# A change to a kernel

A Trainium2 kernel in Tile. Each change is traced through the code before it is run; then its result is given, and at the end why.

## The inputs

From the reference program:

~~~python
D_MODEL = 1024
BATCH = 1
SEQ = 256
DEPTH = 2
N_MIXERS = 2
N_LAYERS_A = (DEPTH + 1) // 2
N_LAYERS_B = DEPTH // 2
D_FF = 2752
FFN_HALF = 0.5
ROPE_THETA = 500000.0
ROT_FRAC = 4
Q_BLOCK = 128
EPS = 1e-6
N_MOD = 9
A_HEADS = 16
A_HEAD_DIM = 64
A_KV_DIM = 64
IDX_HEADS = 8
IDX_DIM = 64
TOPK_MAX = 256
A_Q = A_HEADS * A_HEAD_DIM
A_IN = A_Q + 2 * A_KV_DIM + IDX_HEADS * IDX_DIM + IDX_DIM + IDX_HEADS
B_HEADS = 8
B_HEAD_DIM = 64
B_V_DIM = 2 * B_HEAD_DIM
B_QK = 2 * B_HEADS * B_HEAD_DIM
B_IN = 2 * B_QK + B_HEADS * B_V_DIM
kernel_name = "hybrid_dsa_diffattn_macaron_adaln"
_drawn_inputs = setup_inputs
def setup_inputs(seed: int = 0) -> dict:
    key = jax.random.key(seed)
    ks = jax.random.split(key, 18)
    f32 = jnp.float32
    def nrm(k, shape, fan_in, scale=1.0):
        return jax.random.normal(k, shape, f32) * (scale * fan_in ** -0.5)
    x = jax.random.normal(ks[0], (BATCH, SEQ, D_MODEL), f32)
    c = jax.random.normal(ks[1], (BATCH, D_MODEL), f32)
    offsets = jax.random.randint(ks[2], (BATCH, 1), 0, 1024, dtype=jnp.int32)
    positions = offsets + jnp.arange(SEQ, dtype=jnp.int32)[None, :]
    return {
        "x": x,
        "c": c,
        "positions": positions,
        "ada_w": nrm(ks[3], (DEPTH, D_MODEL, N_MOD * D_MODEL), D_MODEL, 0.5),
        "ada_b": 0.02 * jax.random.normal(ks[4], (DEPTH, N_MOD * D_MODEL), f32),
        "pre_norm": 1.0 + 0.05 * jax.random.normal(ks[5], (DEPTH, 3, D_MODEL), f32),
        "post_norm": 1.0 + 0.05 * jax.random.normal(ks[6], (DEPTH, 3, D_MODEL), f32),
        "ffn_w_gate": nrm(ks[7], (DEPTH, 2, D_MODEL, D_FF), D_MODEL),
        "ffn_w_up": nrm(ks[8], (DEPTH, 2, D_MODEL, D_FF), D_MODEL),
        "ffn_w_down": nrm(ks[9], (DEPTH, 2, D_FF, D_MODEL), D_FF),
        "dsa_w_in": nrm(ks[10], (N_LAYERS_A, D_MODEL, A_IN), D_MODEL),
        "dsa_w_out": nrm(ks[11], (N_LAYERS_A, A_HEADS * A_KV_DIM, D_MODEL), A_HEADS * A_KV_DIM),
        "diff_w_in": nrm(ks[12], (N_LAYERS_B, D_MODEL, B_IN), D_MODEL),
        "diff_w_out": nrm(ks[13], (N_LAYERS_B, B_HEADS * B_V_DIM, D_MODEL), B_HEADS * B_V_DIM),
        "diff_lambda": 0.1 * jax.random.normal(ks[14], (N_LAYERS_B, 4, B_HEAD_DIM), f32),
        "diff_subln": 1.0 + 0.05 * jax.random.normal(ks[15], (N_LAYERS_B, B_V_DIM), f32),
    }
def setup_inputs(seed=0):
    import zlib
    import numpy as np
    out = dict(_drawn_inputs(seed))
    spreads = {}
    factors = {}
    for name, (base, spread) in spreads.items():
        noise = np.random.default_rng([zlib.crc32(name.encode()), seed]).standard_normal(out[name].shape)
        drawn = base * np.exp(spread * noise) if base else spread * noise
        out[name] = __import__('jax').numpy.asarray(drawn.astype(out[name].dtype))
    for name, factor in factors.items():
        out[name] = (out[name] * factor).astype(out[name].dtype)
    return out
~~~

## The kernel

This version passes the check below. Parts that the changes do not touch are left out, as marked.

~~~python
import math
from contextlib import ExitStack
import concourse.bass as bass
import concourse.tile as tile
from concourse import mybir
from concourse._compat import with_exitstack
F32 = mybir.dt.float32
F32R = mybir.dt.float32r
I32 = mybir.dt.int32
AF = mybir.ActivationFunctionType
OP = mybir.AluOpType
AX = mybir.AxisListType
PSUM = bass.MemoryType.PSUM
D = 1024
DFF = 2752
EPS = 1e-6
EPS_COL = 0.032
INV_FREQ = [500000.0 ** (-i / 16.0) for i in range(0, 16, 2)]
NEG = -1e30
LAM_INIT = 0.8 - 0.6 * math.exp(-0.3 * 1)
HALF = 480
JOINT = [[960, 512], [1472, 512], [1984, 512], [2496, 256]]
LAG = 5
WBUFS = 7
RAWBUFS = 5
URGENT = 300
LAGX = 2
LAGN = 3
FDEL = [1, 3]
SETUP = [54, 60]
APRI = 0
TPRI = [200, 200]
BGSTART = [29, 2, 0, 0, 0, 4]
BGEND = [2, 2, 6, 5, 6, 0]
PEJ = [3, 2, 2, 3]
PIECES = [(i * 256, 256) for i in range(4)]
BIGBUFS = 11
MODBUFS = 5
BGCUM = [20, 24, 40, 55, 60, 64]
def bcast_rows(ap, n):
    return bass.AP(tensor=ap.tensor, offset=ap.offset, ap=[[0, 128], [1, n]])
@with_exitstack
def trunk(ctx, tc, x, c, positions, ada_w, ada_b, pre_norm, post_norm, ffn_w_gate, ffn_w_up,
          ffn_w_down, dsa_w_in, dsa_w_out, diff_w_in, diff_w_out, diff_lambda, diff_subln, out):
    nc = tc.nc
    consts = ctx.enter_context(tc.tile_pool(name="consts", bufs=1))
    wpool = ctx.enter_context(tc.tile_pool(name="wpool", bufs=WBUFS))
    rawp = ctx.enter_context(tc.tile_pool(name="rawp", bufs=RAWBUFS))
    actp = ctx.enter_context(tc.tile_pool(name="actp", bufs=1))
    tmpp = ctx.enter_context(tc.tile_pool(name="tmpp", bufs=4))
    small = ctx.enter_context(tc.tile_pool(name="small", bufs=2))
    psum = ctx.enter_context(tc.tile_pool(name="psum", bufs=1, space=PSUM))
    def urgent():
        return tc.high_priority(offset=URGENT)
    def tmp(name, shape=(128, 1024), dt=F32):
        return tmpp.tile(list(shape), dt, name=name, tag="tmp")
    def big(name, shape, dt=F32):
        return actp.tile(list(shape), dt, name=name, tag="big", bufs=BIGBUFS)
    def acc_tile(name):
        return psum.tile([128, 2, 512], F32, name=name, tag="acc", bufs=2)
    def tr_tile(name):
        return psum.tile([128, 4, 128], F32, name=name, tag="tr", bufs=2)
    def s_tile(name):
        return psum.tile([128, 4, 128], F32, name=name, tag="sc", bufs=2)
    def half(hf):
        return slice(hf * 512, (hf + 1) * 512)
    def flat(t):
        return t.rearrange("p a b -> p (a b)")
    HT = consts.tile([128, 2, 2, 8, 128], F32R, name="HT")
    crow = consts.tile([128, 8], F32, name="crow")
    nc.sync.dma_start(crow, c.rearrange("o (p j) -> (o p) j", j=8))
    X = []
    for t in range(2):
        xt = consts.tile([128, D + 2], F32, name=f"x{t}")
        nc.vector.memset(xt[:, D:D + 2], EPS_COL)
        X.append(xt)
    epsc = consts.tile([128, 1], F32, name="epsc")
    nc.vector.memset(epsc, EPS)
    jp = tmp("jp", (128, 128), I32)
    nc.gpsimd.iota(jp, pattern=[[1, 128]], base=0, channel_multiplier=-1)
    ident = consts.tile([128, 128], F32, name="ident")
    nc.vector.tensor_scalar(ident, jp, 0.0, None, op0=OP.is_equal)
    negc = consts.tile([128, 256], F32, name="negc")
    nc.vector.memset(negc[:, 0:128], 0.0)
    nc.vector.tensor_scalar(negc[:, 128:256], jp, 0.0, -NEG, op0=OP.is_gt, op1=OP.mult)
    ones = consts.tile([128, 128], F32, name="ones")
    nc.vector.memset(ones, 1.0)
    onesr = consts.tile([128, 128], F32R, name="onesr")
    nc.vector.tensor_copy(onesr, ones)
    mhalf = consts.tile([128, 8], F32, name="mhalf")
    nc.vector.memset(mhalf, -0.5)
    scond = consts.tile([128, 8], F32, name="scond")
    nc.scalar.activation(scond, crow, AF.Silu)
    cos2 = consts.tile([128, 2, 16], F32, name="cos2")
    sin2 = consts.tile([128, 2, 16], F32, name="sin2")
    lamneg = consts.tile([128, 1], F32, name="lamneg")
    sublnc = consts.tile([128, 1], F32, name="sublnc")
    def setup_rope():
        pi = small.tile([128, 2], I32, name="pi", bufs=1)
        nc.sync.dma_start(pi, positions.rearrange("o (t p) -> p (o t)", p=128))
        pf = small.tile([128, 2], F32, name="pf", bufs=1)
        nc.vector.tensor_copy(pf, pi)
        invf = small.tile([128, 8], F32, name="invf", bufs=1)
        for i in range(8):
            nc.vector.memset(invf[:, i:i + 1], INV_FREQ[i])
        ang = small.tile([128, 2, 8], F32, name="ang", bufs=1)
        for t in range(2):
            nc.vector.tensor_scalar(ang[:, t, :], invf, pf[:, t:t + 1], None, op0=OP.mult)
        kk = small.tile([128, 2, 8], F32, name="kk", bufs=1)
        magic = 12582912.0
        nc.vector.tensor_scalar(kk, ang, 1.0 / (2 * math.pi), magic, op0=OP.mult, op1=OP.add)
        nc.vector.tensor_scalar(kk, kk, magic, None, op0=OP.subtract)
        c1 = 6.28125
        c2 = math.floor((2 * math.pi - c1) * 2 ** 19) / 2 ** 19
        c3 = 2 * math.pi - c1 - c2
        for cc in (c1, c2, c3):
            nc.vector.scalar_tensor_tensor(ang, kk, -cc, ang, op0=OP.mult, op1=OP.add)
        nc.vector.tensor_scalar(ang, ang, math.pi, -math.pi, op0=OP.min, op1=OP.max)
        an = small.tile([128, 2, 8], F32, name="an", bufs=1)
# ... lines 120 to 126 left out
    def setup_diff():
        lb = small.tile([128, 4, 64], F32, name="lb", bufs=1)
        nc.sync.dma_start(lb.rearrange("p a b -> p (a b)"), bcast_rows(diff_lambda, 256))
        pr = small.tile([128, 2, 64], F32, name="lpr", bufs=1)
        nc.vector.tensor_tensor(pr, lb[:, 0:4:2, :], lb[:, 1:4:2, :], op=OP.mult)
        sm = small.tile([128, 2], F32, name="lsm", bufs=1)
        nc.vector.tensor_reduce(sm, pr, AX.X, OP.add)
        nc.scalar.activation(sm, sm, AF.Exp)
        nc.vector.tensor_tensor(lamneg, sm[:, 1:2], sm[:, 0:1], op=OP.subtract)
        nc.vector.tensor_scalar(lamneg, lamneg, -LAM_INIT, None, op0=OP.add)
        nc.sync.dma_start(sublnc, diff_subln.rearrange("o d -> d o"))
        nc.vector.tensor_scalar(sublnc, sublnc, 1.0 - LAM_INIT, None, op0=OP.mult)
    blocks = []
    block_of = []
    def add_matrix(w, k_tot, c0, n, r0=0):
        for k0 in range(0, k_tot, 256):
            rows = min(256, k_tot - k0)
            for j in range((rows + 127) // 128):
                block_of.append((len(blocks), j))
            blocks.append((w, r0 + k0, rows, c0, n, False))
    def add_joint(w, c0, n):
        rows = 128 * 1024 // n
        for k0 in range(0, D, rows):
            block_of.append((len(blocks), 0))
            blocks.append((w, k0, rows, c0, n, True))
    def add_ffn(l, s):
        gate, up, down = ffn_w_gate[l, s], ffn_w_up[l, s], ffn_w_down[l, s]
        if (l, s) == (0, 0):
            for k0 in range(0, D, 256):
                b = len(blocks)
                block_of.extend([(b, 0), (b + 1, 0), (b, 1), (b + 1, 1)])
                blocks.append((gate, k0, 256, 0, 2 * HALF, False))
                blocks.append((up, k0, 256, 0, HALF, False))
            add_matrix(up, D, HALF, HALF)
        else:
            add_matrix(gate, D, 0, 2 * HALF)
            add_matrix(up, D, 0, 2 * HALF)
        for c0, n in JOINT:
            add_joint(gate, c0, n)
            add_joint(up, c0, n)
        add_matrix(down, 2 * HALF, 0, D)
        add_matrix(down, DFF - 2 * HALF, 0, D, r0=2 * HALF)
# ... lines 169 to 179 left out
    W = {}
    def halves_of(raw, hl):
        nc.scalar.copy(hl[0], raw)
        nc.vector.tensor_tensor(hl[1], raw, hl[0].bitcast(F32), op=OP.subtract)
    def make_block(b):
        w, k0, rows, c0, n, joint = blocks[b]
        src = w[k0:k0 + rows, c0:c0 + n]
        if joint:
            raw = rawp.tile([128, rows // 128, n], F32, name="raw", tag="raw")
            nc.sync.dma_start(raw, src.rearrange("(j p) n -> p j n", p=128))
            hl = wpool.tile([128, 2, rows // 128, n], F32R, name="wj", tag="whl")
            halves_of(raw, (hl[:, 0], hl[:, 1]))
            return [hl]
        raw = rawp.tile([128, 2, 1024], F32, name="raw", tag="raw")
        full = rows // 128
        rest = rows - full * 128
        nc.sync.dma_start(raw[:, 0:full, 0:n], src[0:full * 128].rearrange("(j p) n -> p j n", p=128))
        if rest:
            for p in (0, 64):
                nc.sync.dma_start(raw[p:p + 64, full, 0:n], src[full * 128:rows])
        made = []
        for j in range(full + (1 if rest else 0)):
            r = 128 if j < full else rest
            hl = wpool.tile([128, 2, 1024], F32R, name="whl", tag="whl")
            nc.scalar.copy(hl[:, 0, 0:n], raw[:, j, 0:n])
            nc.vector.tensor_tensor(hl[0:r, 1, 0:n], raw[0:r, j, 0:n], hl[0:r, 0, 0:n].bitcast(F32), op=OP.subtract)
            made.append(hl)
        return made
    def weight(i):
        b, j = block_of[i]
        if b not in W:
            W[b] = make_block(b)
        return W[b][j]
    pos = [0, 0]
    def mm(t, acc, a_hl, k, halves, first, last, rows=128):
        w = weight(pos[t])
        pos[t] += 1
        hi = a_hl[0:rows, 0, k, :]
        lo = a_hl[:, 1, k, :]
        seq = []
        if rows == 128:
            steps = ((hi, 0, 128), (hi, 1, 128), (lo, 0, 128))
        else:
            steps = ((a_hl[:, 0, k, :], 0, 128), (hi, 1, rows))
        for lhs, part, r in steps:
            c0 = 0
            for hf, n in enumerate(halves):
                seq.append((hf, lhs, w[0:r, part, c0:c0 + n], n))
                c0 += n
        if last:
            seq.sort(key=lambda m: m[0])
        seen = set()
        for i, (hf, lhs, rhs, n) in enumerate(seq):
            nc.tensor.matmul(acc[:, hf, 0:n], lhs, rhs, start=(first and hf not in seen),
                             stop=(last and i % 3 == 2))
            seen.add(hf)
    def mm_joint(acc, k0, n, first, last):
        w = weight(pos[0])
        pos[0] += 1
        pos[1] += 1
        kt = 1024 // n
        nb = n // 128
        a = acc.rearrange("p a (b m) -> p (a b) m", m=256)
        for j in range(kt):
            for b in range(nb):
                for i, (wp, hp) in enumerate(((0, 0), (0, 1), (1, 0))):
                    nc.tensor.matmul(a[:, b, :], w[:, wp, j, b * 128:(b + 1) * 128], HT[:, :, hp, k0 + j, :],
                                     start=(first and j == 0 and i == 0 and b % 2 == 0),
                                     stop=(last and j == kt - 1 and i == 2), skip_group_check=True)
    MOD = {}
    def mod_tile(n, name):
        MOD.setdefault(n, {})[name] = t = consts.tile([128, D], F32, name=name, tag="mod", bufs=MODBUFS)
        return t
    def ada_items(n, part):
        l, s = divmod(n, 3)
        c0 = (3 * s + part) * D
        box = {}
        def begin():
            box["a"] = a = mod_tile(n, ("sh", "g", "pg")[part])
            nc.gpsimd.memset(a, 0.0)
            nc.sync.dma_start(a[0:1, :], ada_b[l:l + 1, c0:c0 + 1024])
        def go(i):
            raw = rawp.tile([128, 2, 1024], F32, name="araw", tag="raw")
            nc.sync.dma_start(raw, ada_w[l, :, c0:c0 + 1024].rearrange("(p j) n -> p j n", j=8)[:, 2 * i:2 * i + 2, :])
            a = box["a"]
            with tc.high_priority(offset=APRI):
                for j in range(2):
                    nc.vector.scalar_tensor_tensor(a, raw[:, j, :], scond[:, 2 * i + j:2 * i + j + 1], a,
                                                   op0=OP.mult, op1=OP.add)
        def end():
            a = box["a"]
            hl = rawp.tile([128, 2, 1024], F32R, name="ahl", tag="raw")
            if part:
                pb = tmp("pnb")
                nc.sync.dma_start(pb, bcast_rows((post_norm if part == 2 else pre_norm)[l, s], D))
            nc.scalar.copy(hl[:, 0, :], a)
            nc.vector.tensor_tensor(hl[:, 1, :], a, hl[:, 0, :].bitcast(F32), op=OP.subtract)
            m = a
            for hf in range(2):
                sl = half(hf)
                ps = tr_tile("ps_m")
                nc.tensor.matmul(flat(ps), onesr, hl[:, 0, sl], start=True, stop=False)
                nc.tensor.matmul(flat(ps), onesr, hl[:, 1, sl], start=False, stop=True)
                if part == 0:
                    nc.scalar.copy(m[:, sl], flat(ps))
                elif part == 1:
                    nc.vector.scalar_tensor_tensor(m[:, sl], flat(ps), 1.0, pb[:, sl], op0=OP.add, op1=OP.mult)
                else:
                    nc.vector.scalar_tensor_tensor(m[:, sl], flat(ps), 1.0 if s == 1 else 0.5, pb[:, sl],
                                                   op0=OP.mult, op1=OP.mult)
        def item(i):
            if i == 0:
                begin()
            go(i)
            if i == 3:
                end()
# ... lines 296 to 317 left out
        ps = flat(tr_tile("ps_mod0"))[:, 0:2 * n]
# ... lines 319 to 330 left out
        nc.tensor.matmul(ps, ones, flat(a), start=False, stop=True)
        nc.vector.scalar_tensor_tensor(m["g"][:, c], ps[:, n:2 * n], 1.0, pn, op0=OP.add, op1=OP.mult)
        nc.scalar.copy(m["sh"][:, c], ps[:, 0:n])
    def rstd_of(ss, n, name):
        r = small.tile([128, 8], F32, name=name, tag="rstd", bufs=4)
        nc.vector.tensor_scalar(r[:, 0:n], ss, EPS, None, op0=OP.add)
        nc.gpsimd.tensor_tensor(r[:, 0:n], r[:, 0:n], mhalf[:, 0:n], op=OP.pow)
        return r
    def split(dst, part, src, rows=128):
        nc.scalar.copy(dst[0:rows, 0, part, :], src)
        nc.vector.tensor_tensor(dst[0:rows, 1, part, :], src, dst[0:rows, 0, part, :].bitcast(F32),
                                op=OP.subtract)
    def normed(t):
        xt = X[t]
        ss = small.tile([128, 2], F32, name="ss", tag="ss", bufs=4)
        r = small.tile([128, 1], F32, name="rstd", tag="rstd1", bufs=4)
        for hf, w in enumerate((512, 513)):
            junk = tmp("junk", (128, 513))
            nc.scalar.activation(junk[:, 0:w], xt[:, hf * 512:hf * 512 + w], AF.Square, scale=1.0 / 32,
                                 accum_out=ss[:, hf:hf + 1])
        nc.scalar.activation(r, ss[:, 0:1], AF.Identity, bias=ss[:, 1:2])
        nc.gpsimd.tensor_tensor(r, r, mhalf[:, 0:1], op=OP.pow)
        return r, HT[:, t]
    def modulated(n, t, r, hT, k0, m):
        c = slice(k0 * 128, (k0 + m) * 128)
        h = tmp("h", (128, m * 128))
        nc.vector.tensor_tensor(h, X[t][:, c], MOD[n]["g"][:, c], op=OP.mult)
        nc.vector.scalar_tensor_tensor(h, h, r, MOD[n]["sh"][:, c], op0=OP.mult, op1=OP.add)
        ps = tr_tile("ps_x")
        for j in range(m):
            nc.tensor.transpose(ps[:, j, :], h[:, j * 128:(j + 1) * 128], ident)
        split(hT, slice(k0, k0 + m), ps[:, 0:m, :])
    FIRST = {}
# ... lines 364 to 376 left out
    def prenorm(t, n):
        r, hT = normed(t)
        for q in range(2):
            modulated(n, t, r, hT, 4 * q, 4)
        return hT
    def transposed(hT, src, q, scale=None):
        ps = tr_tile("ps_a")
        for j in range(4):
            k = 4 * q + j
            nc.tensor.transpose(ps[:, j, :], src[:, k * 128:(k + 1) * 128], ident)
        if scale is None:
            split(hT, slice(4 * q, 4 * q + 4), ps)
        else:
            c = slice(4 * q, 4 * q + 4)
            nc.scalar.activation(hT[:, 0, c, :], ps, AF.Copy, scale=scale)
            nc.vector.scalar_tensor_tensor(hT[:, 1, c, :], ps, scale, hT[:, 0, c, :].bitcast(F32),
                                           op0=OP.mult, op1=OP.subtract)
    def postnorm(t, y, n, last=False):
        ss = small.tile([128, 2], F32, name="ssy", tag="ssy", bufs=4)
        r = small.tile([128, 1], F32, name="rstdy", tag="rstd1", bufs=4)
        u = tmp("u")
        for hf in range(2):
# ... lines 399 to 404 left out
        for hf in range(2):
            nc.vector.tensor_tensor(u[:, half(hf)], y[:, hf, :], MOD[n]["pg"][:, half(hf)], op=OP.mult)
        for hf in range(2):
            h = half(hf)
            nc.vector.scalar_tensor_tensor(X[t][:, h], u[:, h], r, X[t][:, h], op0=OP.mult, op1=OP.add)
            if last:
                nc.sync.dma_start(out[0, t * 128:(t + 1) * 128, h], X[t][:, h])
    def matmuls(t, acc, a_hl, halves, k_tiles=8):
        for k in range(k_tiles):
            yield
            mm(t, acc, a_hl, k, halves, k == 0, k == k_tiles - 1)
    JOINED = {}
    def ffn(t, n):
# ... lines 418 to 491 left out
        y = acc_tile("ydown")
        for k, (a, rows) in enumerate(acts):
            yield
            mm(t, y, a, 0, (512, 512), k == 0, k == len(acts) - 1, rows=rows)
        with urgent():
            postnorm(t, y, n, last=(n == 5))
    def rope(v, g, t):
        ab = tmp("rab", (128, 2, 16, 16))
        a, b = ab[:, 0], ab[:, 1]
        cs = cos2[:, t, None, :].to_broadcast([128, g, 16])
        s0 = sin2[:, t, None, 0:8].to_broadcast([128, g, 8])
        s1 = sin2[:, t, None, 8:16].to_broadcast([128, g, 8])
        nc.vector.tensor_tensor(a[:, 0:g, :], v[:, :, 0:16], cs, op=OP.mult)
        nc.vector.tensor_tensor(b[:, 0:g, 0:8], v[:, :, 8:16], s0, op=OP.mult)
        nc.vector.tensor_tensor(b[:, 0:g, 8:16], v[:, :, 0:8], s1, op=OP.mult)
        nc.vector.tensor_tensor(v[:, :, 0:16], a[:, 0:g, :], b[:, 0:g, :], op=OP.add)
    SH = {}
    def blocks_T(src, n, dst=None, hl=None):
        for q in range(0, n, 4):
            m = min(4, n - q)
            ps = tr_tile("ps_b")
            for j in range(m):
                nc.tensor.transpose(ps[:, j, :], src[:, (q + j) * 128:(q + j + 1) * 128], ident)
            if dst is not None:
                nc.scalar.copy(dst(q, m), ps[:, 0:m, :])
            if hl is not None:
                nc.scalar.copy(hl(0, q, m), ps[:, 0:m, :])
                nc.vector.tensor_tensor(hl(1, q, m), ps[:, 0:m, :], hl(0, q, m).bitcast(F32), op=OP.subtract)
    def product(out, lhs, rhs):
        if not isinstance(lhs, tuple):
            nc.tensor.matmul(out, lhs, rhs, start=True, stop=True)
            return
        for i, (a, b) in enumerate(((0, 0), (0, 1), (1, 0))):
            nc.tensor.matmul(out, lhs[a], rhs[b], start=(i == 0), stop=(i == 2), skip_group_check=True)
    def softmax(P, nk, S, negmask, mn, sums, h0):
        for i, si in enumerate(S):
            nc.vector.tensor_tensor_reduce(P[:, i, 0:nk], si, negmask, 1.0, 3.4e38, OP.add, OP.min,
                                           mn[:, h0 + i:h0 + i + 1])
        for i in range(len(S)):
            nc.scalar.activation(P[:, i, 0:nk], P[:, i, 0:nk], AF.Exp, bias=mn[:, h0 + i:h0 + i + 1], scale=-1.0,
                                 accum_out=sums[:, h0 + i:h0 + i + 1])
    def pipelined(n, stages):
        for i in range(n + len(stages) - 1):
            for d in range(len(stages) - 1, -1, -1):
                if stages[d] and 0 <= i - d < n:
                    stages[d](i - d)
    def dsa(t, n):
        with urgent():
            nk = 128 * (t + 1)
            nb = t + 1
            keys = slice(t * 128, (t + 1) * 128)
            hT = prenorm(t, n)
            if t == 0:
                SH["kk"] = small.tile([128, 2, 128], F32, name="kk32", bufs=1)
                SH["kkhl"] = big("kkhl", (128, 2, 2, 256), F32R)
                SH["v"] = small.tile([128, 2, 64], F32, name="vdsa", bufs=1)
            kk, kkhl, v = SH["kk"], SH["kkhl"], SH["v"]
        pa = acc_tile("projA")
        yield from matmuls(t, pa, hT, (384, 328))
        with urgent():
            A = tmp("pA", (128, 712))
            nc.scalar.copy(A[:, 0:384], pa[:, 0, 0:384])
            nc.scalar.copy(A[:, 384:712], pa[:, 1, 0:328])
            rope(A[:, 128:704].rearrange("p (g d) -> p g d", d=64), 9, t)
            rope(A[:, 0:64].rearrange("p (g d) -> p g d", d=64), 1, t)
            kd = tmp("kd", (128, 2, 2, 64))
            nc.vector.tensor_copy(kd[:, 0], A[:, None, 0:64].to_broadcast([128, 2, 64]))
            nc.vector.tensor_copy(kd[:, 1], A[:, None, 640:704].to_broadcast([128, 2, 64]))
            wi = small.tile([128, 8], F32, name="wi")
            nc.vector.tensor_scalar(wi, A[:, 704:712], 8 ** -0.5 * 64 ** -0.5, None, op0=OP.mult)
            nc.vector.tensor_copy(v[:, t, :], A[:, 64:128])
            kdf = kd.rearrange("p a b d -> p (a b d)")
            sw = big("score", (128, 3, 256))
            score, work, negbias = sw[:, 0, 0:nk], sw[:, 1, 0:nk], sw[:, 2, 0:nk]
            if t == 0:
                qiT = big("qi32", (128, 4, 128))
                qT = big("q32", (128, 8, 128))
                blocks_T(A[:, 128:640], 4, dst=lambda i, m: qiT[:, i:i + m, :])
                blocks_T(kdf, 2, dst=lambda i, m: kk[:, i:i + m, :], hl=lambda p, i, m: kkhl[:, p, i:i + m, keys])
            else:
                qiT = [big("qihl", (128, 2, 4, 128), F32R)]
                qT = [big("qhl", (128, 2, 4, 128), F32R) for _ in range(2)]
                blocks_T(A[:, 128:640], 4, hl=lambda p, i, m: qiT[0][:, p, i:i + m, :])
                blocks_T(kdf, 2, hl=lambda p, i, m: kkhl[:, p, i:i + m, keys])
            def qk(out, qt, which, h):
                p = slice(64 * (h % 2), 64 * (h % 2) + 64)
                b = h // 2
                if t == 0:
                    product(out, qt[p, b, :], kk[p, which, :])
                else:
                    product(out, (qt[b // 4][p, 0, b % 4, :], qt[b // 4][p, 1, b % 4, :]),
                            (kkhl[p, 0, which, :], kkhl[p, 1, which, :]))
            per = 512 // nk
            groups = []
            for g in range(0, 16, 2 * per):
                for par in range(2):
                    groups.append([g + par + 2 * j for j in range(per)])
            box = {}
            def logits(gi):
                S = flat(s_tile("dsaL"))
                for j, i in enumerate(groups[gi]):
                    qk(S[:, j * nk:(j + 1) * nk], qiT, 1, i)
                rl = big("relu", (128, 512))
                nc.scalar.activation(rl, S, AF.Relu)
                box[gi] = rl
            def score_up(gi):
                for j, i in enumerate(groups[gi]):
                    nc.vector.scalar_tensor_tensor(score, box[gi][:, j * nk:(j + 1) * nk], wi[:, i:i + 1],
                                                   score if i else negc[:, 256 - nk:256],
                                                   op0=OP.mult, op1=OP.add if i else OP.subtract)
            pipelined(2 * nb, [logits, score_up])
        with tc.high_priority(offset=TPRI[t]):
            m8 = small.tile([128, 8], F32, name="m8")
# ... lines 605 to 609 left out
            nc.vector.tensor_scalar(negbias, work, -2e38, -NEG, op0=OP.is_gt, op1=OP.mult)
            nc.vector.tensor_tensor(negbias, negbias, negc[:, 256 - nk:256], op=OP.add)
        qa = acc_tile("projQ")
        yield from matmuls(t, qa, hT, (512, 512))
        with urgent():
            q = tmp("q")
            for hf in range(2):
                nc.scalar.activation(q[:, half(hf)], qa[:, hf, :], AF.Copy, scale=-0.125)
            rope(q.rearrange("p (g d) -> p g d", d=64), 16, t)
            if t == 0:
                blocks_T(q, 8, dst=lambda i, m: qT[:, i:i + m, :])
            else:
                blocks_T(q, 8, hl=lambda p, i, m: qT[i // 4][:, p, 0:m, :])
            O = acc_tile("dsaO")
            sums = small.tile([128, 16], F32, name="sums")
            mn = small.tile([128, 16], F32, name="mn")
            upg = per // 2
            sb, pb, ptb = {}, {}, {}
            def heads_of(u):
                return groups[u // upg][2 * (u % upg):2 * (u % upg) + 2]
            def scores(u):
                g = u // upg
                if u % upg == 0:
                    sb[g] = flat(s_tile("dsaS"))
                    for j, h in enumerate(groups[g]):
                        qk(sb[g][:, j * nk:(j + 1) * nk], qT, 0, h)
            def soft(u):
                PP = big("PP", (128, 2, 512))
                P = PP[:, 0].rearrange("p (a b) -> p a b", b=256)
                j = 2 * (u % upg)
                softmax(P, nk, [sb[u // upg][:, (j + i) * nk:(j + i + 1) * nk] for i in range(2)], negbias, mn, sums,
                        2 * u)
                pb[u] = P, PP[:, 1].rearrange("p (a b) -> p a b", b=128)
            def turn(u):
                ps = tr_tile("ps_p")
                for i in range(2):
                    for b in range(nb):
                        nc.tensor.transpose(ps[:, i * nb + b, :], pb[u][0][:, i, b * 128:(b + 1) * 128], ident)
                PT = pb[u][1]
                nc.scalar.copy(PT[:, 0:2 * nb, :], ps[:, 0:2 * nb, :])
                ptb[u] = PT
            def values(u):
                for i, h in enumerate(heads_of(u)):
                    for b in range(nb):
                        nc.tensor.matmul(flat(O)[:, h * 64:(h + 1) * 64], ptb[u][:, i * nb + b, :], v[:, b, :],
                                         start=(b == 0), stop=(b == nb - 1), skip_group_check=True)
            rs = small.tile([128, 16], F32, name="rsd")
            o = tmp("o")
            oT = HT[:, t]
            def finish(u):
                if u % 4 < 3:
                    return
                hf = u // 4
                rv = rs[:, 8 * hf:8 * hf + 8].rearrange("p (g j c) -> p g j c", j=per, c=2)
                sv = sums[:, 8 * hf:8 * hf + 8].rearrange("p (g c j) -> p g c j", c=2, j=per)
                for c2 in range(2):
                    nc.vector.reciprocal(rv[:, :, :, c2], sv[:, :, c2, :])
                nc.vector.tensor_tensor(o[:, half(hf)].rearrange("p (h d) -> p h d", d=64),
                                        O[:, hf, :].rearrange("p (h d) -> p h d", d=64),
                                        rs[:, hf * 8:(hf + 1) * 8, None].to_broadcast([128, 8, 64]), op=OP.mult)
                transposed(oT, o, hf)
            pipelined(8, [scores, soft, turn, values] + [None] * FDEL[0] + [finish])
        y = acc_tile("ydsa")
        yield from matmuls(t, y, oT, (512, 512))
        with urgent():
            postnorm(t, y, n)
    def diff(t, n):
        with urgent():
            nk = 128 * (t + 1)
            nb = t + 1
            keys = slice(t * 128, (t + 1) * 128)
            hT = prenorm(t, n)
            if t == 0:
                SH["khl"] = [[big("diffk", (128, 4, 256), F32R) for _ in range(2)] for _ in range(2)]
                SH["kq"] = [big("diffkq", (128, 8, 128)) for _ in range(2)]
            kq, khl = SH["kq"], SH["khl"]
        ka = acc_tile("projK")
        yield from matmuls(t, ka, hT, (512, 512))
        with urgent():
            k = tmp("ksb")
            for hf in range(2):
                nc.scalar.copy(k[:, half(hf)], ka[:, hf, :])
            rope(k.rearrange("p (g d) -> p g d", d=64), 16, t)
            blocks_T(k, 8, dst=(lambda i, m: kq[0][:, i:i + m, :]) if t == 0 else None,
                     hl=lambda p, i, m: khl[p][i // 4][:, 0:m, keys])
        qa = acc_tile("projQd")
        yield from matmuls(t, qa, hT, (512, 512))
        with urgent():
            q = tmp("qd")
            for hf in range(2):
                nc.scalar.activation(q[:, half(hf)], qa[:, hf, :], AF.Copy, scale=-0.125)
            rope(q.rearrange("p (g d) -> p g d", d=64), 16, t)
            if t == 0:
                blocks_T(q, 8, dst=lambda i, m: kq[1][:, i:i + m, :])
            else:
                qT = [big("diffq", (128, 2, 4, 128), F32R) for _ in range(2)]
                blocks_T(q, 8, hl=lambda p, i, m: qT[i // 4][:, p, 0:m, :])
            def qk(out, cc, h):
                p = slice(64 * (h % 2), 64 * (h % 2) + 64)
                b = h // 2
                if t == 0:
                    product(out, kq[1][p, 4 * cc + b, :], kq[0][p, 4 * cc + b, :])
                else:
                    product(out, (qT[cc][p, 0, b, :], qT[cc][p, 1, b, :]), (khl[0][cc][p, b, :], khl[1][cc][p, b, :]))
            mn = small.tile([128, 16], F32, name="mn")
            sums = small.tile([128, 16], F32, name="sums")
            rs = small.tile([128, 16], F32, name="rsd")
            ss = small.tile([128, 8], F32, name="sso")
            per = 256 // nk
            order = []
            for g in range(0, 8, 2 * per):
                for par in range(2):
                    order += [g + par + 2 * j for j in range(per)]
            sb, pb, ptb = {}, {}, {}
            def scores(u):
                if u % per == 0:
                    sb[u // per] = flat(s_tile("diffS"))
                    for j in range(per):
                        for cc in range(2):
                            a = (2 * j + cc) * nk
                            qk(sb[u // per][:, a:a + nk], cc, order[u + j])
            def soft(u):
                h = order[u]
                P = big("Pd", (128, 2, 256))
                S = sb[u // per]
                j = u % per
                softmax(P, nk, [S[:, (2 * j + cc) * nk:(2 * j + cc + 1) * nk] for cc in range(2)],
                        negc[:, 256 - nk:256], mn, sums, 2 * h)
                pb[u] = P
            def blend(u):
                h = order[u]
                P = pb[u]
                f = rs[:, h:h + 1]
                nc.vector.reciprocal(f, sums[:, 2 * h + 1:2 * h + 2])
                nc.vector.tensor_scalar(f, f, sums[:, 2 * h:2 * h + 1], lamneg, op0=OP.mult, op1=OP.mult)
                nc.vector.scalar_tensor_tensor(P[:, 0, 0:nk], P[:, 1, 0:nk], f, P[:, 0, 0:nk],
                                               op0=OP.mult, op1=OP.add)
            together = 4 // nb
            PT = [big("PTd", (128, 8, 128)) for _ in range(nb)]
            tb = {}
            def turn(u):
                if u % together == 0:
                    tb[0] = tr_tile("ps_p")
                p0 = nb * (u % together)
                for b in range(nb):
                    nc.tensor.transpose(tb[0][:, p0 + b, :], pb[u][:, 0, b * 128:(b + 1) * 128], ident)
                if u % together == together - 1:
                    a = nb * (u + 1) - 4
                    nc.scalar.copy(PT[a // 8][:, a % 8:a % 8 + 4, :], tb[0])
            pipelined(8, [scores, soft, blend, turn])
        va = acc_tile("projV")
        yield from matmuls(t, va, hT, (512, 512))
        with urgent():
            SH["v", t] = big("diffv", (128, 1024))
            for hf in range(2):
                nc.scalar.copy(SH["v", t][:, half(hf)], va[:, hf, :])
            O = acc_tile("diffO")
            Of = flat(O)
            def values(u):
                h = order[u]
                for b in range(nb):
                    a = nb * u + b
                    nc.tensor.matmul(Of[:, h * 128:(h + 1) * 128], PT[a // 8][:, a % 8, :],
                                     SH["v", b][:, h * 128:(h + 1) * 128], start=(b == 0), stop=(b == nb - 1),
                                     skip_group_check=True)
            o = tmp("od")
            oT = HT[:, t]
            def finish(u):
# ... lines 778 to 781 left out
                e = small.tile([128, 4], F32, name="epss")
# ... lines 783 to 792 left out
                transposed(oT, o, hf, scale=sublnc[:, 0:1])
            pipelined(8, [values] + [None] * FDEL[1] + [finish])
        y = acc_tile("ydiff")
        yield from matmuls(t, y, oT, (512, 512))
        with urgent():
            postnorm(t, y, n)
    SUB = [ffn, dsa, ffn, ffn, diff, ffn]
    FSTEP = 16 + 2 * sum(8 * w // 1024 for _, w in JOINT) + (2 * HALF + 127) // 128 + (DFF - 2 * HALF) // 128
    NSTEP = [FSTEP + 8, 24, FSTEP, FSTEP, 32, FSTEP]
    ENDS = [sum(NSTEP[:n + 1]) for n in range(6)]
    bg = []
    made = [0]
    CUM = [0] + BGCUM
    def stream(t):
        for n in range(6):
            yield from SUB[n](t, n)
    def background():
        p = max(pos)
        n = min(i for i in range(6) if p <= ENDS[i])
        i = p - (ENDS[n] - NSTEP[n])
        while later and p >= later[0][0]:
            later.pop(0)[1]()
        i0 = BGSTART[n]
        part = min(1.0, max(0.0, (i - i0) / (NSTEP[n] - BGEND[n] - i0)))
        want = CUM[n] + math.ceil(part * (CUM[n + 1] - CUM[n]))
        while made[0] < want:
            bg[made[0]]()
            made[0] += 1
# ... lines 821 to 829 left out
    def lag():
        left = min(e - pos[0] for e in ENDS if e >= pos[0])
        return LAG + (LAGX if left < LAGN else 0)
    waits = False
    while alive[0] or alive[1]:
        t = 0 if alive[0] and not waits and (pos[0] - pos[1] < lag() or not alive[1]) else 1
        waits = False
        if alive[t]:
            try:
                waits = next(gens[t]) == "wait"
            except StopIteration:
                alive[t] = False
        background()
_INS = ['x', 'c', 'positions', 'ada_w', 'ada_b', 'pre_norm', 'post_norm', 'ffn_w_gate', 'ffn_w_up',
        'ffn_w_down', 'dsa_w_in', 'dsa_w_out', 'diff_w_in', 'diff_w_out', 'diff_lambda', 'diff_subln']
def kernel(**inputs):
    import numpy as _np
    import concourse.bacc as _bacc
    from concourse.bass_utils import run_bass_kernel_spmd as _run
    nc = _bacc.Bacc("TRN2", target_bir_lowering=False, num_devices=1)
    arrays, args = {}, []
    for name in _INS:
        a = _np.ascontiguousarray(inputs[name])
        arrays[f"in_{name}_dram"] = a
        args.append(nc.dram_tensor(f"in_{name}_dram", a.shape, mybir.dt.from_np(a.dtype), kind="ExternalInput").ap())
    args.append(nc.dram_tensor("out_0_dram", (1, 256, 1024), F32, kind="ExternalOutput").ap())
# ... lines 856 to 860 left out
~~~

## The check

Each version is built for the chip and then run in the instruction-level simulator with its race detector on. The run must end, and the outputs must be finite and agree with the reference within bounds. A version can fail by a data race, a semaphore race, a deadlock, NaN or inf, wrong values, a read of memory that it has not written, or a refusal by the build. The simulator fills memory that was never written with NaN and refuses most reads of bytes that still belong to an earlier tile. Tile gives a tile its slot at its first write; tiles of one tag take their slots in the order in which the code first writes them, while other ready work may be reordered; a deadlock over slots is found when the kernel is built. The race detector takes semaphore waits and drains, with what follows from them, as order. Queue order serves between TensorE's matmuls and transposes, except in the row-tile case below; on another engine it does not order a compute instruction's write after an earlier compute instruction's read, whatever the distance. It also counts as data races, when nothing orders them, two engines on one PSUM bank and 32-partition quadrant, reads included; two matmuls from different row tiles of one tiling mode into one bank and quadrant; and two Pool instructions in which different Q7 cores both read or both write the same 16 partitions, the cores being counted from each operand's start partition. A wait on an engine's compute instruction covers its earlier compute instructions. Most reads of SBUF or PSUM bytes last written under another tensor's name are refused, padding included.

## Change 1, to the kernel above

~~~diff
--- before.py
+++ after.py
@@ -203,6 +203,8 @@
             hl = wpool.tile([128, 2, 1024], F32R, name="whl", tag="whl")
             nc.scalar.copy(hl[:, 0, 0:n], raw[:, j, 0:n])
             nc.vector.tensor_tensor(hl[0:r, 1, 0:n], raw[0:r, j, 0:n], hl[0:r, 0, 0:n].bitcast(F32), op=OP.subtract)
+            if r < 128:
+                nc.gpsimd.memset(hl[r:128, 1, 0:n].bitcast(F32), 0.0)
             made.append(hl)
         return made
     def weight(i):
@@ -214,24 +216,23 @@
     def mm(t, acc, a_hl, k, halves, first, last, rows=128):
         w = weight(pos[t])
         pos[t] += 1
-        hi = a_hl[0:rows, 0, k, :]
+        hi = a_hl[:, 0, k, :]
         lo = a_hl[:, 1, k, :]
         seq = []
+        steps = [(hi, 0), (hi, 1)]
         if rows == 128:
-            steps = ((hi, 0, 128), (hi, 1, 128), (lo, 0, 128))
-        else:
-            steps = ((a_hl[:, 0, k, :], 0, 128), (hi, 1, rows))
-        for lhs, part, r in steps:
+            steps.append((lo, 0))
+        for lhs, part in steps:
             c0 = 0
             for hf, n in enumerate(halves):
-                seq.append((hf, lhs, w[0:r, part, c0:c0 + n], n))
+                seq.append((hf, lhs, w[:, part, c0:c0 + n], n))
                 c0 += n
         if last:
             seq.sort(key=lambda m: m[0])
         seen = set()
         for i, (hf, lhs, rhs, n) in enumerate(seq):
             nc.tensor.matmul(acc[:, hf, 0:n], lhs, rhs, start=(first and hf not in seen),
-                             stop=(last and i % 3 == 2))
+                             stop=(last and i % len(steps) == len(steps) - 1))
             seen.add(hf)
     def mm_joint(acc, k0, n, first, last):
         w = weight(pos[0])
@@ -542,8 +543,8 @@
             keys = slice(t * 128, (t + 1) * 128)
             hT = prenorm(t, n)
             if t == 0:
-                SH["kk"] = small.tile([128, 2, 128], F32, name="kk32", bufs=1)
-                SH["kkhl"] = big("kkhl", (128, 2, 2, 256), F32R)
+                SH["kk"] = small.tile([128, 2, 2, 128], F32, name="kk32", bufs=1)
+                SH["kkhl"] = [big("kkhl", (128, 2, 2, 256), F32R) for _ in range(2)]
                 SH["v"] = small.tile([128, 2, 64], F32, name="vdsa", bufs=1)
             kk, kkhl, v = SH["kk"], SH["kkhl"], SH["v"]
         pa = acc_tile("projA")
@@ -554,43 +555,44 @@
             nc.scalar.copy(A[:, 384:712], pa[:, 1, 0:328])
             rope(A[:, 128:704].rearrange("p (g d) -> p g d", d=64), 9, t)
             rope(A[:, 0:64].rearrange("p (g d) -> p g d", d=64), 1, t)
-            kd = tmp("kd", (128, 2, 2, 64))
-            nc.vector.tensor_copy(kd[:, 0], A[:, None, 0:64].to_broadcast([128, 2, 64]))
-            nc.vector.tensor_copy(kd[:, 1], A[:, None, 640:704].to_broadcast([128, 2, 64]))
+            kd = tmp("kd", (128, 2, 4, 64))
+            nc.gpsimd.memset(kd[:, :, 1:3, :], 0.0)
+            nc.vector.tensor_copy(kd[:, 0, 0:4:3, :], A[:, None, 0:64].to_broadcast([128, 2, 64]))
+            nc.vector.tensor_copy(kd[:, 1, 0:4:3, :], A[:, None, 640:704].to_broadcast([128, 2, 64]))
             wi = small.tile([128, 8], F32, name="wi")
             nc.vector.tensor_scalar(wi, A[:, 704:712], 8 ** -0.5 * 64 ** -0.5, None, op0=OP.mult)
             nc.vector.tensor_copy(v[:, t, :], A[:, 64:128])
-            kdf = kd.rearrange("p a b d -> p (a b d)")
+            def keys_T(which):
+                blocks_T(kd[:, which].rearrange("p b d -> p (b d)"), 2,
+                         dst=(lambda i, m: kk[:, which]) if t == 0 else None,
+                         hl=lambda p, i, m: kkhl[which][:, p, :, keys])
             sw = big("score", (128, 3, 256))
             score, work, negbias = sw[:, 0, 0:nk], sw[:, 1, 0:nk], sw[:, 2, 0:nk]
             if t == 0:
                 qiT = big("qi32", (128, 4, 128))
                 qT = big("q32", (128, 8, 128))
                 blocks_T(A[:, 128:640], 4, dst=lambda i, m: qiT[:, i:i + m, :])
-                blocks_T(kdf, 2, dst=lambda i, m: kk[:, i:i + m, :], hl=lambda p, i, m: kkhl[:, p, i:i + m, keys])
+                keys_T(1)
+                keys_T(0)
             else:
                 qiT = [big("qihl", (128, 2, 4, 128), F32R)]
                 qT = [big("qhl", (128, 2, 4, 128), F32R) for _ in range(2)]
                 blocks_T(A[:, 128:640], 4, hl=lambda p, i, m: qiT[0][:, p, i:i + m, :])
-                blocks_T(kdf, 2, hl=lambda p, i, m: kkhl[:, p, i:i + m, keys])
-            def qk(out, qt, which, h):
-                p = slice(64 * (h % 2), 64 * (h % 2) + 64)
-                b = h // 2
+                keys_T(1)
+                keys_T(0)
+            def qk(out, qt, which, b):
                 if t == 0:
-                    product(out, qt[p, b, :], kk[p, which, :])
+                    product(out, qt[:, b, :], flat(kk[:, which]))
                 else:
-                    product(out, (qt[b // 4][p, 0, b % 4, :], qt[b // 4][p, 1, b % 4, :]),
-                            (kkhl[p, 0, which, :], kkhl[p, 1, which, :]))
+                    product(out, (qt[b // 4][:, 0, b % 4, :], qt[b // 4][:, 1, b % 4, :]),
+                            (flat(kkhl[which][:, 0]), flat(kkhl[which][:, 1])))
             per = 512 // nk
-            groups = []
-            for g in range(0, 16, 2 * per):
-                for par in range(2):
-                    groups.append([g + par + 2 * j for j in range(per)])
+            groups = [list(range(g, g + per)) for g in range(0, 16, per)]
             box = {}
             def logits(gi):
                 S = flat(s_tile("dsaL"))
-                for j, i in enumerate(groups[gi]):
-                    qk(S[:, j * nk:(j + 1) * nk], qiT, 1, i)
+                for j in range(0, per, 2):
+                    qk(S[:, j * nk:(j + 2) * nk], qiT, 1, groups[gi][j] // 2)
                 rl = big("relu", (128, 512))
                 nc.scalar.activation(rl, S, AF.Relu)
                 box[gi] = rl
@@ -631,8 +633,8 @@
                 g = u // upg
                 if u % upg == 0:
                     sb[g] = flat(s_tile("dsaS"))
-                    for j, h in enumerate(groups[g]):
-                        qk(sb[g][:, j * nk:(j + 1) * nk], qT, 0, h)
+                    for j in range(0, per, 2):
+                        qk(sb[g][:, j * nk:(j + 2) * nk], qT, 0, groups[g][j] // 2)
             def soft(u):
                 PP = big("PP", (128, 2, 512))
                 P = PP[:, 0].rearrange("p (a b) -> p a b", b=256)
@@ -660,10 +662,7 @@
                 if u % 4 < 3:
                     return
                 hf = u // 4
-                rv = rs[:, 8 * hf:8 * hf + 8].rearrange("p (g j c) -> p g j c", j=per, c=2)
-                sv = sums[:, 8 * hf:8 * hf + 8].rearrange("p (g c j) -> p g c j", c=2, j=per)
-                for c2 in range(2):
-                    nc.vector.reciprocal(rv[:, :, :, c2], sv[:, :, c2, :])
+                nc.vector.reciprocal(rs[:, 8 * hf:8 * hf + 8], sums[:, 8 * hf:8 * hf + 8])
                 nc.vector.tensor_tensor(o[:, half(hf)].rearrange("p (h d) -> p h d", d=64),
                                         O[:, hf, :].rearrange("p (h d) -> p h d", d=64),
                                         rs[:, hf * 8:(hf + 1) * 8, None].to_broadcast([128, 8, 64]), op=OP.mult)
@@ -681,7 +680,14 @@
             hT = prenorm(t, n)
             if t == 0:
                 SH["khl"] = [[big("diffk", (128, 4, 256), F32R) for _ in range(2)] for _ in range(2)]
-                SH["kq"] = [big("diffkq", (128, 8, 128)) for _ in range(2)]
+                SH["kq"] = big("diffkq", (128, 8, 128))
+                qP = [big("diffq", (128, 8, 128)) for _ in range(2)]
+            else:
+                qP = [[big("diffq", (128, 2, 4, 128), F32R) for _ in range(2)] for _ in range(2)]
+            for par in range(2):
+                z = slice(64 - 64 * par, 128 - 64 * par)
+                for qt in [qP[par]] if t == 0 else qP[par]:
+                    nc.gpsimd.memset(qt[z].bitcast(F32), 0.0)
             kq, khl = SH["kq"], SH["khl"]
         ka = acc_tile("projK")
         yield from matmuls(t, ka, hT, (512, 512))
@@ -690,7 +696,7 @@
             for hf in range(2):
                 nc.scalar.copy(k[:, half(hf)], ka[:, hf, :])
             rope(k.rearrange("p (g d) -> p g d", d=64), 16, t)
-            blocks_T(k, 8, dst=(lambda i, m: kq[0][:, i:i + m, :]) if t == 0 else None,
+            blocks_T(k, 8, dst=(lambda i, m: kq[:, i:i + m, :]) if t == 0 else None,
                      hl=lambda p, i, m: khl[p][i // 4][:, 0:m, keys])
         qa = acc_tile("projQd")
         yield from matmuls(t, qa, hT, (512, 512))
@@ -699,27 +705,31 @@
             for hf in range(2):
                 nc.scalar.activation(q[:, half(hf)], qa[:, hf, :], AF.Copy, scale=-0.125)
             rope(q.rearrange("p (g d) -> p g d", d=64), 16, t)
-            if t == 0:
-                blocks_T(q, 8, dst=lambda i, m: kq[1][:, i:i + m, :])
-            else:
-                qT = [big("diffq", (128, 2, 4, 128), F32R) for _ in range(2)]
-                blocks_T(q, 8, hl=lambda p, i, m: qT[i // 4][:, p, 0:m, :])
+            for cc in range(2):
+                ps = tr_tile("ps_b")
+                for j in range(4):
+                    nc.tensor.transpose(ps[:, j, :], q[:, (4 * cc + j) * 128:(4 * cc + j + 1) * 128], ident)
+                for par in range(2):
+                    z = slice(64 * par, 64 * par + 64)
+                    if t == 0:
+                        nc.scalar.copy(qP[par][z, 4 * cc:4 * cc + 4, :], ps[z])
+                    else:
+                        hi, lo = qP[par][cc][z, 0], qP[par][cc][z, 1]
+                        nc.scalar.copy(hi, ps[z])
+                        nc.vector.tensor_tensor(lo, ps[z], hi.bitcast(F32), op=OP.subtract)
             def qk(out, cc, h):
-                p = slice(64 * (h % 2), 64 * (h % 2) + 64)
-                b = h // 2
+                b, par = h // 2, h % 2
                 if t == 0:
-                    product(out, kq[1][p, 4 * cc + b, :], kq[0][p, 4 * cc + b, :])
+                    product(out, qP[par][:, 4 * cc + b, :], kq[:, 4 * cc + b, :])
                 else:
-                    product(out, (qT[cc][p, 0, b, :], qT[cc][p, 1, b, :]), (khl[0][cc][p, b, :], khl[1][cc][p, b, :]))
+                    qt = qP[par][cc]
+                    product(out, (qt[:, 0, b, :], qt[:, 1, b, :]), (khl[0][cc][:, b, :], khl[1][cc][:, b, :]))
             mn = small.tile([128, 16], F32, name="mn")
             sums = small.tile([128, 16], F32, name="sums")
             rs = small.tile([128, 16], F32, name="rsd")
             ss = small.tile([128, 8], F32, name="sso")
             per = 256 // nk
-            order = []
-            for g in range(0, 8, 2 * per):
-                for par in range(2):
-                    order += [g + par + 2 * j for j in range(per)]
+            order = list(range(8))
             sb, pb, ptb = {}, {}, {}
             def scores(u):
                 if u % per == 0:
@@ -846,7 +856,7 @@
     import numpy as _np
     import concourse.bacc as _bacc
     from concourse.bass_utils import run_bass_kernel_spmd as _run
-    nc = _bacc.Bacc("TRN2", target_bir_lowering=False, num_devices=1)
+    nc = _bacc.Bacc("TRN2", target_bir_lowering=False, num_devices=1, dynamic_dma_scratch_size=8192)
     arrays, args = {}, []
     for name in _INS:
         a = _np.ascontiguousarray(inputs[name])
~~~

### Trace

1. The hunks, in order.
 - `make_block`: a Pool `memset` zeroes rows r..127 of the low part of a short weight tile (tag `whl`).
 - `mm`: operands always span 128 rows; a short tile has two steps, and `stop` counts by `len(steps)`.
 - `dsa`, keys: `kk` becomes [128,2,2,128]; `kkhl` becomes two tiles of tag `big`.
 - `dsa`, `kd`: [128,2,4,64] with zeroed middle blocks; `keys_T`; `qk` takes a block b and gives two heads at once.
 - `dsa`, `groups`, `logits`, `scores`, `finish`: heads in plain order.
 - `diff`, prologue: one `kq`; zero-padded `qP`, two `big` tiles for t=0 and four for t=1, half zeroed by Pool before projK.
 - `diff`, queries: transposes copied by halves; `qk` at full height; `order` is 0..7.
 - `kernel`: `dynamic_dma_scratch_size=8192`.

2. Short weight tile. 2752-960 = 1792 = 14·128, and 960 = 7·128+64, so r = 64 in the last tile of the first down matrix. The load `for p in (0, 64)` fills both halves of `raw`, and the high copy covers all 128 rows. Low rows 0..63 come from Vector, rows 64..127 from the new memset. Are all 128 rows written before the matmul? Yes: n = 1024, and both writes cover columns 0..1023. The left operand `a_hl[:, 0, k, :]` was already read at full height by step one, so its second read meets the same bytes, and finite values times zero add nothing. Who fills its lower half is in the left-out ffn lines. Pool touches SBUF only, which is legal.

3. `stop`. After the sort a short last tile would give four entries, two per half, with stop at i = 1 and 3. A full one gives six, with stop at 2 and 5. `start` goes to the first matmul of each half, each half one bank. Closed.

4. `dsa` keys. `kd[:, which]` is [d,0,0,d], 256 columns. Block 0 transposed puts keys in rows 0..63 and zeros below; block 1 puts zeros above and keys in rows 64..127. The Pool memset covers blocks 1 and 2, the Vector copies `0:4:3` cover 0 and 3: every byte is written. For t=0, `flat(kk[:, which])` is 256 columns, matching `S[:, j*nk:(j+2)*nk]`. For t=1, `flat(kkhl[which][:, 0])` is 512 columns, one bank. Block b holds heads 2b and 2b+1, so output halves are even then odd, matching `groups[gi][j]`, j+1. Keys 0..127 of `kkhl` are written by t=0, 128..255 by t=1. Shapes agree.

5. `dsa` order. For t=0, per = 4, groups [0..3],[4..7],...; `logits` runs 2 groups, 8 heads. For t=1, per = 2, four groups, 8 heads. i = 0 takes the `negc` branch first. `heads_of(u)` is 2u, 2u+1, and `sums` is indexed 2u+i, so the plain reciprocal over 8 columns is right. Middle trip u=3 at t=1: head 6, 7, sums 6, 7.

6. `dsa` slots. Tag `big` has 11 slots. Long-lived tiles: `kkhl` 2; t=0 score, qi32, q32; t=1 score, qihl, two qhl. That is 9 even if all overlap, leaving two for relu and PP. No cycle appears here.

7. `diff` values. For even h, `qP[0]` keeps rows 0..63 and has zeros in 64..127; odd h the reverse (`z = 64-64*par`). The copies fill the other half for both cc. The product with full-height keys gives one head's logits. `order` 0..7 with per = 2 or 1 agrees with `qk(..., order[u + j])` and `sums` at 2h. Values close.

8. `diff` slots, the question being whether eleven suffice now that the queries' tiles are first written in the prologue. Sizes are unchanged: 8·128·4 = 4096 bytes and 2·4·128·4 = 4096, one slot each. t=0 writes `qP` in its prologue: 2 slots.

9. When does t=1 reach its prologue? Let E be `ENDS[3]`. Past E, `left` is large and `lag()` is 5. With pos[1] = E-1, t=0 is taken until pos[0] = E+4; then t=1 does its last ydown matmul, runs on through postnorm and `diff`'s prologue, and writes its four `qP` tiles. At that point t=0 has issued 4 of projK's 8 matmuls. The extra LAGX near E only sends t=0 to E+1 early; t=1 then catches up to a difference of 4 before t=0 moves again. So t=1's four memsets precede t=0's `blocks_T(k, ...)` in code: 2+4 = 6 slots.

10. t=0's `blocks_T` then writes `kq`, `khl[0][0]`, `khl[1][0]`, and for q=4 `khl[0][1]`, `khl[1][1]`: 5 slots, total 11. The query copies add none. The next first write of the tag is `P = big("Pd", ...)` in `soft(0)` of t=0, the twelfth tile.

11. Which of the eleven can go free before that? The four `khl` and t=1's four `qP` are read by t=1's scores, which come after projQd of t=1 and whose `sc` tiles come after all of t=0's. `kq` and t=0's two `qP` are read until `scores(6)`. For t=0, per = 2, so four `diffS` tiles are used, at u = 0, 2, 4, 6; tag `sc` has `bufs=2`. The third, at u=4, needs the first freed, which needs `soft(0)` and `soft(1)` to read it. `soft(0)` writes `Pd` while reading, and `Pd` has no slot. So scores(4) waits for soft(0), soft(0) for a `big` slot, and every such slot for scores(6) or later. The circle is closed.

12. Could reordering open it? Slots of one tag are taken in code order, so t=1's `qP` cannot be put behind `Pd`. Leftover ffn tiles could only add to the count. Before the change, t=1's query tiles were first written only after its projQd, and t=0 held kq 2 + khl 4, leaving five slots for `Pd` and the rest; that accounts for the constant 11.

13. Other places. The Pool memsets start at partition 0 or 64 and touch different bytes from the copies; Tile's dependencies order them with later full-height reads. `kk` grows by 1 KiB, and the scratch shrinks; the SBUF total cannot be formed from the printed lines. The Trainium skill's SBUF page names the 16 KiB per partition as the descriptor carveout, so shrinking it frees room, though the kernel's remaining lines are left out.

14. Weighing. The numerics trace correctly. The one certain fault is the slot cycle of steps 8 to 11: eleven long-lived tiles fill tag `big` before t=0's first `Pd`, and none is freed without it. The forecast is a deadlock over slots, found when the kernel is built.

Verdict before the run: it deadlocks (chance of passing: 5 in 100).

### Result

The version deadlocked.

~~~text
DeadlockException: Deadlock detected!
Tile diffS_6981 (needed by I-6982, InstMatmult from kernel.py::523) is waiting for a slot of tag 'sc' of pool 'psum' (bufs=2); all of that tag's slots are held by diffS_6939, diffS_6957.
Tile Pd_6944 (needed by I-6945, InstCustomDveAnt from kernel.py::529) is waiting for a slot of tag 'big' of pool 'actp' (bufs=11); all of that tag's slots are held by diffk_6507, diffk_6508, diffk_6509, diffk_6510, diffkq_6511, diffq_6512, diffq_6513, diffq_6658, diffq_6659, diffq_6660, diffq_6661.
Tile whl_7577 (needed by I-7578, InstTensorCopy from kernel.py::204) is waiting for a slot of tag 'whl' (without tag= or offset=, a tile's tag is its name) of pool 'wpool' (bufs=7); all of that tag's slots are held by whl_7422, whl_7425, whl_7454, whl_7457, whl_7548, whl_7551, whl_7574.
Tile araw_7777 (needed by I-7778, InstDMACopy from kernel.py::264) is waiting for a slot of tag 'raw' of pool 'rawp' (bufs=5); all of that tag's slots are held by ahl_7305, raw_7572, raw_7641, raw_7685, raw_7760.
If the tiles on a line above must be live at the same time, raise bufs= for their tag or give some of them another tag.
  line 866, in kernel: with tile.TileContext(nc) as tc:
~~~

## Trying a fix

Steps 9 to 11 found it: `Pd_6944` waits behind eleven holders, `diffq_6658` to `6661` being t=1's. Allocate those after projQd; space stays unchanged. Separately, step 13 missed that memsets starting at partition 64 use other Q7 cores than full-height Pool work; start them at 0.

~~~diff
--- before.py
+++ after.py
@@ -203,7 +203,7 @@
             hl = wpool.tile([128, 2, 1024], F32R, name="whl", tag="whl")
             nc.scalar.copy(hl[:, 0, 0:n], raw[:, j, 0:n])
+            if r < 128:
+                nc.gpsimd.memset(hl[:, 1, 0:n].bitcast(F32), 0.0)
             nc.vector.tensor_tensor(hl[0:r, 1, 0:n], raw[0:r, j, 0:n], hl[0:r, 0, 0:n].bitcast(F32), op=OP.subtract)
-            if r < 128:
-                nc.gpsimd.memset(hl[r:128, 1, 0:n].bitcast(F32), 0.0)
             made.append(hl)
         return made
@@ -683,10 +683,6 @@
                 SH["kq"] = big("diffkq", (128, 8, 128))
                 qP = [big("diffq", (128, 8, 128)) for _ in range(2)]
-            else:
-                qP = [[big("diffq", (128, 2, 4, 128), F32R) for _ in range(2)] for _ in range(2)]
-            for par in range(2):
-                z = slice(64 - 64 * par, 128 - 64 * par)
-                for qt in [qP[par]] if t == 0 else qP[par]:
-                    nc.gpsimd.memset(qt[z].bitcast(F32), 0.0)
+                for qt in qP:
+                    nc.gpsimd.memset(qt, 0.0)
             kq, khl = SH["kq"], SH["khl"]
         ka = acc_tile("projK")
@@ -706,4 +702,8 @@
                 nc.scalar.activation(q[:, half(hf)], qa[:, hf, :], AF.Copy, scale=-0.125)
             rope(q.rearrange("p (g d) -> p g d", d=64), 16, t)
+            if t == 1:
+                qP = [[big("diffq", (128, 2, 4, 128), F32R) for _ in range(2)] for _ in range(2)]
+                for qt in qP[0] + qP[1]:
+                    nc.gpsimd.memset(qt[:].bitcast(F32), 0.0)
             for cc in range(2):
                 ps = tr_tile("ps_b")
~~~

At t=0 seven `big` tiles stay live, leaving four for `Pd` and `PTd`. At t=1 four `khl`, four `qP` and t=0's `PTd` leave two, enough because each `turn` frees a `Pd` without needing a later one. The full-height memsets are overwritten where the copies land, and Tile orders those writes. The risk is the tight t=1 count, or a fault in float32r or SBUF use that the deadlock hid; passing is likelier than not. Chance of passing: 75 in 100.

The patched version passed the check.

The run confirms that t=1's later `qP` claim opens the slot circle at `BIGBUFS = 11`; the patched version was not run on a chip. It cures the fault and gives up zeroing t=1's padding before projK. No run showed a Pool race, and no hunk ran alone, so the full-height memsets are not proven necessary; they add waits, as `make_block`'s Vector subtraction now follows Pool's memset. The try's count for t=1 leaves out t=1's own two `PTd` tiles, which also take `big` slots while its `Pd` tiles pass through, and both counts leave out any `big` tile that the left-out `ffn` lines may still hold. The passing run shows that the slots suffice, but it does not show that the reason given is complete.

## Why change 1 failed

The deciding rule is Tile's: a tile takes its slot at its first write, in code order within its tag, and here the zeroing memset is that first write. Before the change t=1's `diffq` pair was first written after its projQd, behind t=0's `Pd` tiles in the code, so t=0's softmax found slots. The patched version restores that order for t=1's four tiles.

On a chip. The build stops while the instructions are being ordered, so no program exists and nothing reaches a chip.

The trace in hindsight. Steps 8 to 11 decided it, and the message's holders bear out their count. Step 9 rested on the printed `lag()` and driver loop with lines 821 to 829 left out; the holders confirm its result.

Step 12's count stands, but "that accounts for the constant 11" is not shown: five free slots do not explain why the constant was not larger or smaller.

Step 6's nine is right. It did not work out that two slots are enough for `relu` and `PP`, but the patched version leaves `dsa` as the change made it and passes.

Step 13 left the SBUF total open; the passing run shows that it fits with eleven slots and the scratch of 8192. Its argument about bytes did not weigh which Q7 cores a start at partition 64 selects, and the first run, stopped in the build, could not test that.

To carry over. When a change moves a tile's first write earlier, or adds long-lived tiles to a shared tag, count the tag's simultaneous holders across all interleaved streams against `bufs` at each later first write of that tag. Where they fill it, ask whether one of them can be released without that write; the build deadlocks if none can.
